# A change to a kernel

A Trainium2 kernel in Tile. Each change is traced through the code before it is run; then its result is given, and at the end why.

## The inputs

From the reference program:

~~~python
D_MODEL = 1024
BATCH = 1
SEQ = 1024
DEPTH = 1
N_MEM = 256
D_MIX = D_MODEL
ML_HEADS = 4
ML_DH = D_MIX // 2 // ML_HEADS
ML_W = ML_HEADS * ML_DH
ML_CHUNK = 64
CONV_W = 4
FX_HEADS = 8
FX_DH = (D_MIX - ML_W) // FX_HEADS
FX_W = FX_HEADS * FX_DH
Q_BLOCK = 128
X_HEADS = 4
X_DH = D_MODEL // X_HEADS
D_FF = 4 * D_MODEL
EPS = 1e-6
IN_SIZES = (2 * ML_W, ML_W, ML_W, ML_HEADS, ML_HEADS, FX_W, FX_W, FX_W, FX_HEADS)
IN_COLS = 4 * ML_W + 2 * ML_HEADS + 3 * FX_W + FX_HEADS
kernel_name = "hymba_mlstm_fox_hybrid"
_drawn_inputs = setup_inputs
def setup_inputs(seed: int = 0) -> dict:
    key = jax.random.key(seed)
    ks = jax.random.split(key, 24)
    f32 = jnp.float32
    def w(k, shape, fan_in):
        return jax.random.normal(k, shape, f32) * (fan_in ** -0.5)
    def gain(k, shape):
        return 1.0 + 0.1 * jax.random.normal(k, shape, f32)
    def small(k, shape):
        return 0.01 * jax.random.normal(k, shape, f32)
    return {
        "x": jax.random.normal(ks[0], (BATCH, SEQ, D_MODEL), f32),
        "mem": jax.random.normal(ks[1], (BATCH, N_MEM, D_MODEL), f32),
        "ln1": gain(ks[2], (DEPTH, D_MODEL)),
        "w_in": w(ks[3], (DEPTH, D_MODEL, IN_COLS), D_MODEL),
        "ml_conv_w": w(ks[4], (DEPTH, CONV_W, 2 * ML_W), CONV_W),
        "ml_conv_b": small(ks[5], (DEPTH, 2 * ML_W)),
        "ml_b_i": small(ks[6], (DEPTH, ML_HEADS)),
        "ml_b_f": 3.0 + 0.1 * jax.random.normal(ks[7], (DEPTH, ML_HEADS), f32),
        "ml_norm": gain(ks[8], (DEPTH, ML_W)),
        "fx_b_f": 3.0 + 0.1 * jax.random.normal(ks[9], (DEPTH, FX_HEADS), f32),
        "w_out": w(ks[10], (DEPTH, D_MIX, D_MODEL), D_MIX),
        "ln_x": gain(ks[11], (DEPTH, D_MODEL)),
        "ln_mem": gain(ks[12], (DEPTH, D_MODEL)),
        "w_xq": w(ks[13], (DEPTH, D_MODEL, D_MODEL), D_MODEL),
        "w_xkv": w(ks[14], (DEPTH, D_MODEL, 2 * D_MODEL), D_MODEL),
        "w_xo": w(ks[15], (DEPTH, D_MODEL, D_MODEL), D_MODEL),
        "ln2": gain(ks[16], (DEPTH, D_MODEL)),
        "w_ff1": w(ks[17], (DEPTH, D_MODEL, D_FF), D_MODEL),
        "w_ff2": w(ks[18], (DEPTH, D_FF, D_MODEL), D_FF),
        "ln_f": gain(ks[19], (D_MODEL,)),
    }
def setup_inputs(seed=0):
    import zlib
    import numpy as np
    out = dict(_drawn_inputs(seed))
    spreads = {}
    factors = {'ml_conv_b': 8.0,
     'ml_b_i': 64.0,
     'ml_b_f': 30.192,
     'fx_b_f': 31.696,
     'ln_x': 5.23,
     'ln_mem': 3.704}
    for name, (base, spread) in spreads.items():
        noise = np.random.default_rng([zlib.crc32(name.encode()), seed]).standard_normal(out[name].shape)
        drawn = base * np.exp(spread * noise) if base else spread * noise
        out[name] = __import__('jax').numpy.asarray(drawn.astype(out[name].dtype))
    for name, factor in factors.items():
        out[name] = (out[name] * factor).astype(out[name].dtype)
    return out
~~~

## The kernel

This version passes the check below. Parts that the changes do not touch are left out, as marked.

~~~python
from contextlib import ExitStack
import numpy as np
import concourse.bass as bass
import concourse.tile as tile
from concourse import mybir
from concourse._compat import with_exitstack
F32 = mybir.dt.float32
F32R = mybir.dt.float32r
AF = mybir.ActivationFunctionType
ALU = mybir.AluOpType
PSUM = bass.MemoryType.PSUM
DRAM = bass.MemoryType.DRAM
P = 128
T = 1024
TH = 512
D = 1024
KT = D // P
NM = 256
MLH = 4
FXH = 8
FXD = 64
XH = 4
DFF = 4096
KX = 1
CA, CB = {0: (2, 2), 1: (1, 2), 2: (1, 4)}[KX]
EPS = 1e-6
BIG = 1e30
def log1p_poly(degree=11):
    n = 400
    t = np.cos(np.pi * (np.arange(n) + 0.5) / n)
    x = (t + 1) / 2
    c = np.polynomial.chebyshev.Chebyshev.fit(x, np.log1p(x) / x, degree - 1, domain=[0, 1])
    return [float(v) for v in c.convert(kind=np.polynomial.Polynomial).coef[::-1]]
@with_exitstack
def hybrid_layer(ctx: ExitStack, tc: tile.TileContext, a: dict, out: bass.AP):
    nc = tc.nc
    v, s, g = nc.vector, nc.scalar, nc.gpsimd
    pool = ctx.enter_context(tc.tile_pool(name="sb", bufs=1))
    psum = ctx.enter_context(tc.tile_pool(name="ps", bufs=1, space=PSUM))
    dram = ctx.enter_context(tc.tile_pool(name="dr", bufs=1, space=DRAM))
    count = [0]
    def name(tag):
        count[0] += 1
        return f"{tag}_{count[0]}"
    def sb(tag, shape, bufs, dt=F32):
        return pool.tile(shape, dt, tag=tag, name=name(tag), bufs=bufs)
    def act(dt=F32R):
        return sb("act", [P, 8, TH], 7, dt)
    def quarters(dt=F32):
        t = act(dt).rearrange("p (i a) b -> p i (a b)", i=4)
        return [t[:, i] for i in range(4)]
    BUFS = dict(a=1, b=2, c=2, d=2, e=2, f=2, p=2, y=1)
    def w4(shape=(P, 1024), dt=F32):
        t = sb("w4", [P, 1024], 5, dt)[: shape[0]]
        return t.rearrange("p (a b) -> p a b", b=shape[2]) if len(shape) == 3 else t
    def z4():
        return sb("z4", [P, T + 3], 2)
    def w2(tag, n=512, dt=F32, p=P):
        return sb("r_" + tag, [P, 512], BUFS[tag], dt)[:p, :n]
    def col(tag, n=1, bufs=3):
        return sb("c_" + tag, [P, 8], bufs)[:, :n]
    PBUFS = dict(sc=3, mm=1, m2=1, tp=2, ov=1)
    def ps_tile(tag):
        return psum.tile([P, 512], F32, tag=tag, name=name(tag), bufs=PBUFS[tag])
    def sc():
        return ps_tile("sc")
    def tp():
        return ps_tile("tp")
    def ov_():
        return ps_tile("ov")
    turn = [0]
    banks = ["mm", "tp", "m2", "tp"]
    def mm():
        tag = banks[turn[0] % len(banks)]
        turn[0] += 1
        return ps_tile(tag)
    def const(n, shape, dt=F32):
        return pool.tile(shape, dt, tag=n, name=n, bufs=1)
# ... lines 79 to 92 left out
    vec = const("vec", [P, a["vec"].shape[1]])
    def split(hi, lo, src, scale=None):
        if scale is None:
            s.activation(hi, src, AF.Copy)
            return v.tensor_tensor(out=lo, in0=src, in1=hi.bitcast(F32), op=ALU.subtract)
        else:
            s.activation(hi, src, AF.Copy, scale=scale)
            return v.scalar_tensor_tensor(out=lo, in0=src, scalar=scale, in1=hi.bitcast(F32), op0=ALU.mult, op1=ALU.subtract)
    aid = [v]
    spare = {}
    def rotate(*tags):
        spare[tags] = spare.get(tags, -1) + 1
        return w2(tags[spare[tags] % len(tags)])
    def weights(src, n=1024):
        return weight_parts(weight_load(src, n))
    def weight_load(src, n=1024):
        raw = sb("wr", [P, 1024], 2)[:, :n]
        load(raw, src)
        return raw
    def weight_parts(raw):
        n = raw.shape[1]
        hi = sb("wh", [P, 1024], 3, F32R)[:, :n]
        lo = sb("wl", [P, 1024], 3, F32R)[:, :n]
        parts = 2 if aid[0] is g else 1
        for i in range(parts):
            c = slice(i * n // parts, (i + 1) * n // parts)
            s.activation(hi[:, c], raw[:, c], AF.Copy)
        for i in range(parts):
            c = slice(i * n // parts, (i + 1) * n // parts)
            (v if i else aid[0]).tensor_tensor(out=lo[:, c], in0=raw[:, c], in1=hi[:, c].bitcast(F32), op=ALU.subtract)
        return hi, lo
    def mm3(ps, w, x, first, last, more=False):
        nc.tensor.matmul(ps, w[1], x[0], start=first, stop=False, skip_group_check=more)
        nc.tensor.matmul(ps, w[0], x[1], start=False, stop=False, skip_group_check=more)
        nc.tensor.matmul(ps, w[0], x[0], start=False, stop=last, skip_group_check=more)
    def both(pair, f):
        return f(pair[0]), f(pair[1])
    def rsqrt_cols(out_, sums, scale, n):
        var = col("var", n)
        v.tensor_scalar(out=var, in0=sums, scalar1=scale, scalar2=EPS, op0=ALU.mult, op1=ALU.add)
        y = col("y", n)
        g.tensor_tensor(out=y, in0=var, in1=half[:, :n], op=ALU.pow)
        t = col("t", n)
        v.tensor_tensor(out=t, in0=y, in1=y, op=ALU.mult)
        v.tensor_tensor(out=t, in0=t, in1=var, op=ALU.mult)
        v.tensor_scalar(out=t, in0=t, scalar1=-0.5, scalar2=1.5, op0=ALU.mult, op1=ALU.add)
        v.tensor_tensor(out=out_, in0=y, in1=t, op=ALU.mult)
    def spread(ps, cols, n):
        for t in range(n):
            nc.tensor.matmul(ps[:, t * P : (t + 1) * P], cols[:, t : t + 1].broadcast_to([P, P]), ident, start=True, stop=True)
    def sum_cols(ps, src, n):
        for t in range(n):
            nc.tensor.matmul(ps[:, t : t + 1], src[:, t * P : (t + 1) * P], ones, start=True, stop=True)
    def square_sum(acc, x, first, by=s, add=v):
        sq = acc if first else w2("c")[:, : x.shape[-1]]
        if by is s:
            s.activation(sq, x, AF.Square)
        else:
            by.tensor_tensor(out=sq, in0=x, in1=x, op=ALU.mult)
        if not first:
            add.tensor_tensor(out=acc, in0=sq, in1=acc, op=ALU.add)
    def rsqrt_row(acc, r, nt, parts=1, bank=None):
        bank = bank or ov_
        ps = bank()
        for t in range(nt):
            for e in range(parts):
                at = (e * nt + t) * P
                nc.tensor.matmul(ps[:, t : t + 1], acc[:, at : at + P], ones, start=e == 0, stop=e == parts - 1)
        rsqrt_cols(r, ps[:, :nt], 1.0 / D, nt)
        rb = bank()
        spread(rb, r, nt)
        return rb[:, : nt * P]
    row = const("row", [P, T])
    rcol = const("rcol", [P, 8])
    def proj(w, x, tiles, kn=KT, order=None, into=None):
        wv = both(w, lambda t: t.rearrange("p (k c) -> p k c", k=kn))
        for half, n in order or [(hf, n) for n in range(tiles) for hf in range(2)]:
            ps = mm() if into is None else into
            for k in range(kn):
                mm3(ps, both(wv, lambda t: t[:, k, n * P : (n + 1) * P]), both(x[half], lambda t: t[:, k]), k == 0, k == kn - 1)
            yield n, half, ps
    VEC = {}
    at = 0
    for n_, w_ in (("ln1", 8), ("ln_x", 8), ("ln_mem", 8), ("ln2", 8), ("ln_f", 8), ("conv_w", 32), ("conv_b", 8), ("ml_norm", 4), ("b_i", 1), ("b_f", 1)):
        VEC[n_] = at
        at += w_
    load(vec, a["vec"])
    kxd = dram.tile([XH, P, 2, 2, NM], F32, name="kxd")
    vxd = dram.tile([XH, P, 2, 2, NM], F32, name="vxd")
    hmd = dram.tile([P, 2, KT, NM], F32, name="hmd")
# ... lines 183 to 198 left out
    def mem_keys(hm, n):
        w = both(weights(a["w_xk"][n]), lambda t: t.rearrange("p (k c) -> p k c", k=KT))
        ps = mm()
        for k in range(KT):
            mm3(ps[:, :NM], both(w, lambda t: t[:, k]), (hm[:, 0, k], hm[:, 1, k]), k == 0, k == KT - 1)
        lo = w2("p", NM)
        with tc.high_priority():
            v.tensor_tensor(out=lo, in0=ps[:, :NM], in1=row_m, op=ALU.mult)
        hi = w2("p", NM, F32R)
        split(hi, lo.bitcast(F32R), lo)
        load(kxd[n // 2, :, 0, n % 2], hi.bitcast(F32))
        load(kxd[n // 2, :, 1, n % 2], lo)
    def mem_values(hm, hd):
        ws = [both(weights(a["w_xv"][hd, i]), lambda t: t.rearrange("p (k c) -> p k c", k=4)) for i in range(2)]
        for t in range(2):
            ps = mm()[:, :NM]
            for k in range(KT):
                x = (hm[:, 0, k, t * P : (t + 1) * P], hm[:, 1, k, t * P : (t + 1) * P])
                mm3(ps, x, both(ws[k // 4], lambda z: z[:, k % 4]), k == 0, k == KT - 1)
            o = w2("p", dt=F32R).rearrange("p (e c) -> p e c", e=2)
            with tc.high_priority():
                split(o[:, 0], o[:, 1], ps, rcol_m[:, t : t + 1])
            load(vxd[hd, :, :, t], o.bitcast(F32))
# ... lines 222 to 225 left out
    mlqk = dram.tile([MLH, P, 4, T], F32, name="mlqk")
    ogd = dram.tile([MLH, P, T], F32, name="ogd")
    mvd = dram.tile([MLH, P, 8, 2 * P], F32, name="mvd")
    fvd = dram.tile([FXH, P, 8, 2 * FXD], F32, name="fvd")
    fqk = dram.tile([2, 2, 4, P, T], F32, name="fqk")
    def values_sink(dst, n, dim):
        def sink(t, c, ps):
            o = rotate("b", "a", "d", "e", "f").bitcast(F32R).rearrange("p (h e c) -> p h e c", h=n, e=2)
            split(o[:, :, 0], o[:, :, 1], ps.rearrange("p (h c) -> p h c", h=n), rcol[:, t : t + 1])
            load(dst[n * c : n * c + n, :, t].rearrange("h p c -> p h c"), o.bitcast(F32).rearrange("p h e c -> p h (e c)"))
        return sink
    mv_sink = values_sink(mvd, 2, P)
    fv_sink = values_sink(fvd, 4, FXD)
    def load_x(hf, i):
        for k in range(4 * i, 4 * i + 4):
            load(xs[hf][k], a["x"][:, k, hf * TH : hf * TH + TH])
    def load_x(hf, k):
        load(xs[hf][k], a["x"][:, k, hf * TH : hf * TH + TH])
# ... lines 244 to 256 left out
    def cut_x(hf, k):
        split(h[hf][0][:, k], h[hf][1][:, k], xs[hf][k], vec[:, VEC["ln1"] + k :][:, 0:1])
    def first_values(hf, k, t):
        w = both(ws[k // 4], lambda z: z[:, k % 4 * 256 : k % 4 * 256 + 256])
        mm3(tiles[hf][t], both(h[hf], lambda z: z[:, k, t * P : (t + 1) * P]), w, k == 0, k == KT - 1)
    def factors(hf):
        s.activation(row[:, hf * TH : hf * TH + TH], rsqrt_row(accs[hf], rcol[:, 4 * hf : 4 * hf + 4], 4), AF.Copy)
    for k in range(KT):
        c = slice(k % 4 * 256, k % 4 * 256 + 256)
        s.activation(ws[k // 4][0][:, c], raws[k // 4][:, c], AF.Copy)
        (g if k % 2 == 0 and k else v).tensor_tensor(out=ws[k // 4][1][:, c], in0=raws[k // 4][:, c], in1=ws[k // 4][0][:, c].bitcast(F32), op=ALU.subtract)
        cut_x(0, k)
        square_sum(accs[0], xs[0][k], k == 0, g if k % 2 else s)
        for t in range(4):
            first_values(0, k, t)
# ... lines 272 to 285 left out
    GW = 12
# ... lines 287 to 292 left out
    for hf in range(2):
        ps = mm()
        for k in range(KT):
            for p_ in (1, 0):
                nc.tensor.matmul(ps, wg[:, k], h[hf][p_][:, k], start=k == 0 and p_ == 1, stop=k == KT - 1 and p_ == 0)
        sl = slice(hf * TH, hf * TH + TH)
        for dst, q0, b in ((ii, 0, "b_i"), (lf, 64, "b_f")):
# ... lines 300 to 304 left out
    s.activation(e, lf, AF.Abs)
    s.activation(e, e, AF.Exp, scale=-1.0)
    poly = log1p_poly()
    v.tensor_scalar(out=q, in0=e, scalar1=poly[0], scalar2=poly[1], op0=ALU.mult, op1=ALU.add)
# ... lines 309 to 324 left out
    rows = dram.tile([MLH, T], F32, name="rows")
# ... lines 326 to 328 left out
    for dst, src in ((gcol, rel), (emc, top)):
        tps = ov_()
        for j in range(8):
            nc.tensor.transpose(tps[:, j * MLH : (j + 1) * MLH], src[0:MLH, j * P : (j + 1) * P], ident[:MLH, :MLH])
        s.activation(dst.rearrange("p a b -> p (a b)"), tps[:, : 8 * MLH], AF.Copy if dst is gcol else AF.Exp, scale=1.0 if dst is gcol else -1.0)
    decay = dram.tile([2, 2, GW, T], F32, name="decay")
    cut = (w4(dt=F32R)[:GW], w4(dt=F32R)[:GW])
# ... lines 336 to 339 left out
    def token_major(w_src, sink, cs=(0, 1)):
        for c in cs:
            ws = [both(weights(w_src[c, i]), lambda t: t.rearrange("p (k c) -> p k c", k=4)) for i in range(2)]
            for t in range(8):
                hf, tt = divmod(t, 4)
                ps = mm()[:, 0:256]
                for k in range(KT):
                    x = both(h[hf], lambda z: z[:, k, tt * P : (tt + 1) * P])
                    mm3(ps, x, both(ws[k // 4], lambda z: z[:, k % 4]), k == 0, k == KT - 1)
                sink(t, c, ps)
    def conv_silu(n, dst):
# ... lines 351 to 353 left out
        for _, hf, ps in proj(w, h, 1):
# ... lines 355 to 360 left out
        t = z[:, 0:T]
        s.activation(t, y, AF.Tanh, scale=0.5)
        v.scalar_tensor_tensor(out=y, in0=t, scalar=1.0, in1=y, op0=ALU.add, op1=ALU.mult)
        hi, lo = w4(dt=F32R), w4(dt=F32R)
# ... lines 365 to 367 left out
    def fx_project(which, n):
        w = weights(a["w_in"][12 + 4 * which + n])
        for _, hf, ps in proj(w, h, 1):
            lo = w2("p")
            v.scalar_tensor_tensor(out=lo, in0=ps, scalar=1.0 if which else FXD ** -0.5, in1=row[:, hf * TH : hf * TH + TH], op0=ALU.mult, op1=ALU.mult)
            hi = w2("p", dt=F32R)
            split(hi, lo.bitcast(F32R), lo)
            load(fqk[which, 0, n, :, hf * TH : hf * TH + TH], hi.bitcast(F32))
            load(fqk[which, 1, n, :, hf * TH : hf * TH + TH], lo)
    def ml_gate(hd):
        og = w4()
        for _, hf, ps in proj(weights(a["w_in"][8 + hd]), h, 1):
            o = og[:, hf * TH : hf * TH + TH]
            v.tensor_tensor(out=o, in0=ps, in1=row[:, hf * TH : hf * TH + TH], op=ALU.mult)
            s.activation(o, o, AF.Tanh, scale=0.5)
        load(ogd[hd], og)
    token_major(a["w_mv"], mv_sink, (1,))
    token_major(a["w_fv"], fv_sink)
    mem_prepare()
    for hd in range(MLH):
        conv_silu(hd, mlqk[hd, :, 0:2])
        fx_project(0, hd)
        fx_project(1, hd)
        conv_silu(MLH + hd, mlqk[hd, :, 2:4])
        ml_gate(hd)
    mix = dram.tile([2, 2, P, KT, TH], F32, name="mix")
    class Head:
        def __init__(self, hd):
            self.hd = hd
        def load(self):
            hd = self.hd
            t = act()
            for i in range(4):
                load(t[:, 2 * i : 2 * i + 2].rearrange("p a b -> p (a b)").bitcast(F32), mlqk[hd, :, i])
            qk = [t[:, 2 * i : 2 * i + 2].rearrange("p a b -> p (a b)") for i in range(4)]
            self.q, self.k = qk[:2], qk[2:]
            mv = [sb(t, [P, 1024], 3, F32R) for t in ("wh", "wl")]
            for i in range(2):
                load(mv[i].bitcast(F32), mvd[hd, :, 4 * i : 4 * i + 4].rearrange("p t c -> p (t c)"))
            self.mv = [mv[j // 4][:, j % 4 * 256 : j % 4 * 256 + 256] for j in range(8)]
            self.dens, self.sqs = col("dens", 8), col("sqs", 8)
            self.nums = []
        def state(self):
            hd, k = self.hd, self.k
            cols = col("m", 8, 1)
            m0, self.m1, self.n, wc = (cols[:, i:j] for i, j in ((0, 1), (1, 2), (2, 3), (4, 8)))
            load(m0, rows[hd : hd + 1, TH - 1 : TH].broadcast_to([P, 1]))
            s.activation(wc, gcol[:, 0:4, hd], AF.Exp, bias=m0)
            v.tensor_scalar(out=wc, in0=wc, scalar1=float(P) ** -0.5, scalar2=None, op0=ALU.mult)
            v.tensor_scalar(out=self.m1, in0=m0, scalar1=-1.0, scalar2=None, op0=ALU.mult)
            kf = w2("c")
            g.tensor_tensor(out=kf, in0=k[0][:, :TH].bitcast(F32), in1=k[1][:, :TH].bitcast(F32), op=ALU.add)
            kt = mm()
            for j in range(4):
                nc.tensor.transpose(kt[:, j * P : (j + 1) * P], kf[:, j * P : (j + 1) * P], ident)
            kw = w2("c")
            v.tensor_tensor(
                out=kw.rearrange("p (j c) -> p j c", j=4),
                in0=kt.rearrange("p (j c) -> p j c", j=4),
                in1=wc.rearrange("p (j o) -> p j o", o=1).broadcast_to([P, 4, P]),
                op=ALU.mult,
            )
            kh, kl = w2("d", dt=F32R), w2("e", dt=F32R)
            split(kh, kl, kw)
            ps = mm()
            for j in range(4):
                for t in (kl, kh):
                    nc.tensor.matmul(ps[:, 0:256], t[:, j * P : (j + 1) * P], self.mv[j], start=j == 0 and t is kl, stop=j == 3 and t is kh)
            for j in range(4):
                nc.tensor.matmul(ps[:, 256:257], kw[:, j * P : (j + 1) * P], ones, start=j == 0, stop=j == 3, skip_group_check=True)
            c32 = w2("c", P)
            s.activation(c32, ps[:, P : 2 * P], AF.Copy)
            v.tensor_tensor(out=c32, in0=ps[:, 0:P], in1=c32, op=ALU.add)
            c2 = w2("y", 2 * P, F32R)
            self.c = c2[:, 0:P], c2[:, P:]
            v.tensor_copy(self.n, ps[:, 256:257])
            split(*self.c, c32)
        def carry(self):
            hd, q = self.hd, self.q
            e = w2("c")
            load(e, rows[hd : hd + 1, TH:].broadcast_to([P, TH]))
            s.activation(e, e, AF.Exp, bias=self.m1)
            ps = mm()
            mm3(ps, self.c, both(q, lambda t: t[:, TH:]), True, True)
            num, den = w2("f"), w2("b")
            v.tensor_tensor(out=num, in0=ps, in1=e, op=ALU.mult)
            g.tensor_tensor(out=den, in0=q[0][:, TH:].bitcast(F32), in1=q[1][:, TH:].bitcast(F32), op=ALU.add)
            v.scalar_tensor_tensor(out=den, in0=den, scalar=self.n, in1=e, op0=ALU.mult, op1=ALU.mult)
            self.num1, self.den1 = num, den
        def half(self, hf):
            hd, q, k = self.hd, self.q, self.k
            nmb = w2("a")
            load(nmb, rows[hd : hd + 1, hf * TH : hf * TH + TH].broadcast_to([P, TH]))
            num = ps_tile("mm")
            acc = self.den1 if hf else w2("b")
            last = 4 * hf + 3
            for j in range(4 * hf, last + 1):
                d0 = j - 4 * hf
                c0 = min(d0 * P, 256)
                sp = ps_tile("m2")
                ks = both(k, lambda z: z[:, j * P : (j + 1) * P])
                mm3(sp[:, c0:], ks, both(q, lambda z: z[:, hf * TH + c0 : hf * TH + TH]), True, True)
                wt = acc if j == 0 else w2("c")
                s.activation(wt[:, c0:], nmb[:, c0:], AF.Exp, bias=gcol[:, j, hd : hd + 1])
                n_ = d0 * P + P - c0
                g.affine_select(out=wt[:, c0 : c0 + n_], in_=wt[:, c0 : c0 + n_], pattern=[[1, n_]], compare_op=ALU.is_ge, fill=0.0, base=c0 - d0 * P, channel_multiplier=-1)
                v.scalar_tensor_tensor(out=wt[:, c0:], in0=sp[:, c0:], scalar=float(P) ** -0.5, in1=wt[:, c0:], op0=ALU.mult, op1=ALU.mult)
                wh, wl = w2("d", dt=F32R), w2("e", dt=F32R)
                split(wh[:, c0:], wl[:, c0:], wt[:, c0:])
                if j:
                    g.tensor_tensor(out=acc[:, c0:], in0=wt[:, c0:], in1=acc[:, c0:], op=ALU.add)
                vj = self.mv[j]
                mm3(num[:, c0:], (vj[:, :P], vj[:, P:]), (wh[:, c0:], wl[:, c0:]), d0 == 0, j == last)
                yield
            sq = w2("c")
            if hf:
                nsb = self.num1
                v.tensor_tensor(out=nsb, in0=num, in1=nsb, op=ALU.add)
                s.activation(sq, nsb, AF.Square)
            else:
                nsb = w2("f")
                s.activation(nsb, num, AF.Copy)
                s.activation(sq, num, AF.Square)
            ps = ps_tile("m2")
            sum_cols(ps[:, 0:4], acc, 4)
            sum_cols(ps[:, 4:8], sq, 4)
            s.activation(self.dens[:, 4 * hf : 4 * hf + 4], ps[:, 0:4], AF.Abs)
            v.tensor_copy(self.sqs[:, 4 * hf : 4 * hf + 4], ps[:, 4:8])
            self.nums.append(nsb)
        def close(self):
            hd, dens, sqs, fac = self.hd, self.dens, self.sqs, col("fac", 8)
            og = w4()
            load(og, ogd[hd])
            v.tensor_tensor(out=dens, in0=dens, in1=emc[:, :, hd], op=ALU.max)
            rd = col("rd", 8)
            v.reciprocal(rd, dens)
            v.tensor_tensor(out=sqs, in0=sqs, in1=rd, op=ALU.mult)
            v.tensor_tensor(out=sqs, in0=sqs, in1=rd, op=ALU.mult)
            rsqrt_cols(fac, sqs, 1.0 / P, 8)
            v.tensor_tensor(out=fac, in0=fac, in1=rd, op=ALU.mult)
            for hf in range(2):
                fb = mm()
                spread(fb, fac[:, 4 * hf : 4 * hf + 4], 4)
                y = self.nums[hf]
                v.scalar_tensor_tensor(out=y, in0=y, scalar=vec[:, VEC["ml_norm"] + hd : VEC["ml_norm"] + hd + 1], in1=fb, op0=ALU.mult, op1=ALU.mult)
                v.scalar_tensor_tensor(out=y, in0=og[:, hf * TH : hf * TH + TH], scalar=1.0, in1=y, op0=ALU.add, op1=ALU.mult)
                yh, yl = w2("y", dt=F32R), y.bitcast(F32R)
                split(yh, yl, y, 0.5)
                load(mix[hf, 0, :, hd], yh.bitcast(F32))
                load(mix[hf, 1, :, hd], yl.bitcast(F32))
    stacks = []
    for _ in range(2):
        t = act().rearrange("p a b -> p (a b)").rearrange("p (i c) -> p i c", i=4)
        g.memset(t[0:FXD, 2:4].bitcast(F32), 0.0)
        g.memset(t[32:34, 2].bitcast(F32), 1.0)
        g.memset(t[0:2, 3].bitcast(F32), 1.0)
        stacks.append(t)
    def fx_load(hd):
        n, e = divmod(hd, 2)
        hs = stacks[hd % 2]
        rng = slice(e * FXD, e * FXD + FXD)
        lo_, up = slice(0, FXD), slice(FXD, P)
        for rows_, i, which, part in ((lo_, 0, 0, 0), (up, 0, 0, 1), (lo_, 1, 1, 0), (up, 1, 1, 0), (up, 2, 0, 0), (up, 3, 1, 1)):
            load(hs[rows_, i].bitcast(F32), fqk[which, part, n, rng, :])
        for at_, i, sign in ((0, 2, 0), (32, 3, 1)):
            load(hs[at_ : at_ + 2, i].bitcast(F32), decay[sign, :, MLH + hd, :])
    fvs = {}
    def fv_load(hd):
        fvs[hd] = w4((P, 8, P), F32R)
        load(fvs[hd].bitcast(F32), fvd[hd])
    def fx_scores(hd, hf):
        pt = act(F32).rearrange("p a b -> p (a b)").rearrange("p (i c) -> p i c", i=4)
        return pt, fx_score_tiles(hd, hf, pt)
    def fx_score_tiles(hd, hf, pt):
        qs, kh, qs2, kl = (stacks[hd % 2][:, i] for i in range(4))
        for d in range(4):
            i = 4 * hf + d
            wid = (i + 1) * P
            it = slice(i * P, (i + 1) * P)
            mxs, dens, fac = col("mx", 2), col("den", 2), col("rden", 2)
            parts = [(c0, min(c0 + 512, wid)) for c0 in range(0, wid, 512)]
            for e, (c0, c1) in enumerate(parts):
                sp = sc()
                c2 = max(c1, c0 + 256)
                nc.tensor.matmul(sp[:, : c2 - c0], qs2[:, it], kl[:, c0:c2], start=True, stop=False)
                nc.tensor.matmul(sp[:, : c2 - c0], qs[:, it], kh[:, c0:c2], start=False, stop=c1 < wid)
                if c1 == wid:
                    nc.tensor.matmul(sp[:, c1 - c0 - P : c1 - c0], identb, causal, start=False, stop=True)
                v.tensor_reduce(out=mxs[:, e : e + 1], in_=sp[:, : c1 - c0], axis=mybir.AxisListType.X, op=ALU.max, negate=True)
                s.activation(pt[:, d, c0:c1], sp[:, : c1 - c0], AF.Exp, bias=mxs[:, e : e + 1], accum_out=dens[:, e : e + 1])
            if hf:
                m = col("t", 1)
                v.tensor_tensor(out=m, in0=mxs[:, 0:1], in1=mxs[:, 1:2], op=ALU.min)
                s.activation(fac, mxs, AF.Exp, scale=-1.0, bias=m)
                v.tensor_tensor(out=dens, in0=dens, in1=fac, op=ALU.mult)
                v.tensor_tensor(out=dens[:, 0:1], in0=dens[:, 0:1], in1=dens[:, 1:2], op=ALU.add)
                v.reciprocal(dens[:, 0:1], dens[:, 0:1])
                v.tensor_scalar(out=fac, in0=fac, scalar1=dens[:, 0:1], scalar2=None, op0=ALU.mult)
            else:
                v.reciprocal(fac[:, 0:1], dens[:, 0:1])
            for e, (c0, c1) in enumerate(parts):
                g.tensor_scalar(out=pt[:, d, c0:c1], in0=pt[:, d, c0:c1], scalar1=fac[:, e : e + 1], scalar2=1.0, op0=ALU.mult, op1=ALU.mult)
            yield
    def fx_values(hd, hf, pt, om):
        rng = slice(hd % 2 * FXD, hd % 2 * FXD + FXD)
        last = 4 * hf + 3
        ov = ov_()
        for j in range(last + 1):
            d0 = max(0, j - 4 * hf)
            c0 = min(d0 * P, 256)
            ps = tp()
            for d in range(d0, 4):
                nc.tensor.transpose(ps[:, d * P : (d + 1) * P], pt[:, d, j * P : (j + 1) * P], ident)
# ... lines 581 to 588 left out
            nc.tensor.matmul(ov[:, c0:], vt, ph[:, c0:], start=False, stop=j == last)
            yield
        t = w2("p")
        s.activation(t[0:FXD], ov[FXD:], AF.Copy)
        v.tensor_tensor(out=om[rng, hf * TH : hf * TH + TH], in0=ov[0:FXD], in1=t[0:FXD], op=ALU.add)
    x1d = dram.tile([2, P, KT, TH], F32, name="x1d")
    def mix_load(k0, k1, hf):
        t = act().rearrange("p (e k) c -> p e k c", e=2)
        for p_ in range(2):
            load(t[:, p_, : k1 - k0].bitcast(F32), mix[hf, p_, :, k0:k1])
        return [(t[:, 0, k], t[:, 1, k]) for k in range(k1 - k0)]
    def mix_tile(k, hf):
        t = w2("b", dt=F32R), w2("c", dt=F32R)
        for p_ in range(2):
            load(t[p_].bitcast(F32), mix[hf, p_, :, k])
        return t
    def out_proj(w_src, src, hf, sink):
        kn = len(src)
        per = w_src.shape[2] // (kn * P)
        for n in range(KT):
            if n % per == 0:
                w = both(weights(w_src[n // per], kn * per * P), lambda t: t.rearrange("p (k c) -> p k c", k=kn))
            at_ = n % per * P
            ps = mm()
            for k in range(kn):
                mm3(ps, both(w, lambda t: t[:, k, at_ : at_ + P]), src[k], k == 0, k == kn - 1)
            sink(n, hf, ps)
            yield
    def half_sink(n, hf, ps):
        t = rotate("p", "a")
        load(t, a["x"][:, n, hf * TH : hf * TH + TH])
        with tc.high_priority():
            v.tensor_tensor(out=t, in0=ps, in1=t, op=ALU.add)
        load(x1d[hf, :, n], t)
    banks[:] = ["mm", "m2"]
    fx_load(0)
    fv_load(0)
    fx_load(1)
    fv_load(1)
    heads = [Head(hd) for hd in range(MLH)]
    heads[0].load()
    heads[1].load()
    def first_half(hd):
        heads[hd].state()
        yield
        yield from heads[hd].half(0)
    def second_half(hd):
        heads[hd].carry()
        yield
        yield from heads[hd].half(1)
        if hd + 2 < MLH:
            heads[hd + 2].load()
        yield
        heads[hd].close()
    def memory():
        hm = act().rearrange("p a b -> p (a b)").rearrange("p (e k c) -> p e k c", e=2, k=KT)
        load(hm.bitcast(F32), hmd)
        for n in range(8):
            mem_keys(hm, n)
            yield
        for n in range(XH):
            mem_values(hm, n)
            yield
    def first_out():
        for hf in range(2):
            src = mix_load(0, MLH, hf) + [mix_tile(k, hf) for k in range(MLH, MLH + KX)]
            yield from out_proj(a["w_out_a"], src, hf, half_sink)
    mem_steps, out_steps = memory(), first_out()
    def some(steps, n):
        for _ in range(n):
            if next(steps, 0) == 0:
                return
    def merged(*threads):
        done = [0] * len(threads)
        while any(done[i] < n for i, (_, n) in enumerate(threads)):
            i = min((i for i in range(len(threads)) if done[i] < threads[i][1]), key=lambda i: (done[i] + 0.5) / threads[i][1])
            done[i] += 1
            if next(threads[i][0], 0) == 0:
                done[i] = threads[i][1]
    def fx_group(hd, hf, pt, om):
        yield from fx_values(hd, hf, pt, om)
        if hd % 2:
            o = om[:, hf * TH : hf * TH + TH]
            hi, lo = w2("y", dt=F32R), o.bitcast(F32R)
            split(hi, lo, o)
            load(mix[hf, 0, :, MLH + hd // 2], hi.bitcast(F32))
            load(mix[hf, 1, :, MLH + hd // 2], lo.bitcast(F32))
    SIDE = "AB.AB.AB.AB....."
    groups = [(hd, hf) for hd in range(FXH) for hf in range(2)]
    pt, steps = fx_scores(*groups[0])
    some(steps, 9)
    ml = 0
    for at, (hd, hf) in enumerate(groups):
        if hd % 2 == 0 and hf == 0:
            om = z4()[:, :T]
        threads = [(fx_group(hd, hf, pt, om), 9 if hf else 5)]
        if at + 1 < len(groups):
            pt, steps = fx_scores(*groups[at + 1])
            threads.append((steps, 5))
        if SIDE[at] in "AB":
            threads.append(((first_half if SIDE[at] == "A" else second_half)(ml), 7))
            ml += SIDE[at] == "B"
        elif at < 11:
            threads.append((mem_steps, 3))
        else:
            if at == 11:
                threads.append((mem_steps, 4))
            threads.append((out_steps, 2))
        merged(*threads)
        if hf and hd + 2 < FXH:
            fx_load(hd + 2)
            fv_load(hd + 2)
    some(out_steps, 99)
    aid[0] = v
    banks[:] = ["mm", "tp", "m2", "tp"]
    mix_fx = [mix_load(MLH + KX, KT, hf) for hf in range(2)]
    h2 = []
    mix_done = []
    for hf in range(2):
        hi, lo = act(), act()
        acc = w2("b")
        def full_sink(n, hf, ps):
            t = rotate("p", "d", "e")
            load(t, x1d[hf, :, n])
            v.tensor_tensor(out=t, in0=ps, in1=t, op=ALU.add)
            done = load(x1d[hf, :, n], t)
            if hf == 0 and n == KT - 1:
                mix_done.append(done)
            split(hi[:, n], lo[:, n], t, vec[:, VEC["ln_x"] + n :][:, 0:1])
            square_sum(acc, t, n == 0, add=g)
        some(out_proj(a["w_out_b"], mix_fx[hf], hf, full_sink), 99)
        s.activation(row[:, hf * TH : hf * TH + TH], rsqrt_row(acc, col("r", 4), 4), AF.Copy)
        h2.append((hi, lo))
    def cross_head(hd, hf, oh, ol):
        kx, vx = w4(dt=F32R), w4(dt=F32R)
# ... lines 724 to 728 left out
        for kk in range(2):
            t = [rotate(*tags).bitcast(F32R) for tags in ((("b",), ("c",)), (("p",), ("a", "y")))[kk]]
            for _, _, ps in proj(weights(a["w_xq"][2 * hd + kk]), h2, 1, order=[(hf, 0)], into=sc()):
                qf = w2("f")
                v.scalar_tensor_tensor(out=qf, in0=ps, scalar=1.0 / 16.0, in1=row[:, hf * TH : hf * TH + TH], op0=ALU.mult, op1=ALU.mult)
                split(*t, qf)
            q.append(t)
        pts = [(w2("d", dt=F32R), w2("e", dt=F32R)) for _ in range(2)]
        pr = z4()[:, :T].rearrange("p (i c) -> p i c", i=4)
        den, rden, mxc = col("den", 4), col("rden", 4), col("mx", 4)
        sps = [sc().rearrange("p (i c) -> p i c", i=2) for _ in range(2)]
        for i in range(4):
# ... lines 741 to 762 left out
    for hf in range(2):
        oh, ol = act(), act()
        for hd in range(XH):
            cross_head(hd, hf, oh, ol)
        os_.append((oh, ol))
    x2d = dram.tile([P, KT // 2, 2, 2, TH], F32, name="x2d")
    banks[:] = ["mm", "tp", "m2", "tp"]
    room = [t[:, c : c + TH] for t in (w4() for _ in range(5)) for c in (0, TH)] + [w2(t) for t in ("d", "e", "f") * 2]
    ys, rbs = [room[4:12], room[12:] + room[:4]], []
    for hf in range(2):
# ... lines 773 to 781 left out
        if hf == 0:
            rbs.append(rsqrt_row(acc, col("r", 4), 4))
    NB = 8
    ORDER = ("11", "t1", "t3", "t2", "21", "t4", "22")
    right = [dram.tile([7, P, 2, 2, TH], F32, name=f"right{b}") for b in range(NB - 1)]
    plain = dram.tile([4, P, 2, 2, TH], F32, name="plain")
    cycle = ("sc", "mm", "tp", "sc", "m2", "tp", "sc", "ov")
    def bank():
        turn[0] += 1
        return ps_tile(cycle[turn[0] % 8])
    def sub(out_, x, y, by=v):
        by.tensor_tensor(out=out_, in0=x, in1=y, op=ALU.subtract)
    def h_tile():
        t = act()
        return t[:, 0:4], t[:, 4:8]
    H = {c: h_tile() for c in ("11", "21")}
    def raw_pair(p_, n0, n1):
        raws = [sb("wr", [P, 1024], 2) if p_ % 2 else z4()[:, :1024] for _ in range(2)]
        for raw, n in zip(raws, (n0, n1)):
            load(raw, a["w_ff1"][n])
        return raws
# ... lines 803 to 805 left out
    def left_up(p_, group):
# ... lines 807 to 812 left out
        if group == 0:
            h22, l22 = (w2(t, dt=F32R) for t in ("bc" if p_ else "ay"))
            split(h22, l22, x22)
            cuts[p_, 4] = both((h22, l22), lambda t: t.rearrange("p (k c) -> p k c", k=4))
# ... lines 817 to 825 left out
    RIGHTS = {1: "11", 2: "21", 5: "t1", 6: "t2", 3: "22", 7: "t3", 4: "t4"}
    NP = len(todo)
    both_of = lambda p_: [(q_, i) for i in RIGHTS for q_ in (p_, p_ + 1)]
    jobs = both_of(0)
    for p_ in range(2, NP - 2):
        jobs += [(p_, 1)] + ([(p_ - 1, 4)] if p_ > 2 else []) + [(p_, i) for i in (5, 2, 6, 3, 7)]
    jobs += [(NP - 2, 1), (NP - 3, 4)] + both_of(NP - 2)[1:]
    GROUP = {1: 0, 2: 0, 5: 1, 6: 1, 7: 2, 3: 2}
    first = {}
    for at, (p_, i) in enumerate(jobs):
        if i in GROUP:
            first.setdefault((p_, GROUP[i]), at)
    prep = sorted(first, key=first.get)
    LEAD = 5
    def prepare(at):
        while prep and first[prep[0]] <= at + LEAD:
            left_up(*prep.pop(0))
    def cut_h(c, hf, ks=range(4)):
        k0 = 4 if c in ("21", "22", "t4") else 0
        for k in ks:
            ins = split(H[c][0][:, k], H[c][1][:, k], ys[hf][k0 + k])
        return ins
    def scale_h(hf, ks):
        for k in ks:
            v.scalar_tensor_tensor(out=ys[hf][k], in0=ys[hf][k], scalar=vec[:, VEC["ln2"] + k : VEC["ln2"] + k + 1], in1=rbs[hf], op0=ALU.mult, op1=ALU.mult)
# ... lines 851 to 875 left out
    def squared(x, y):
        s.activation(x, y, AF.Relu)
        s.activation(x, x, AF.Square)
    class Pair:
        def __init__(self, p_):
            self.p_ = p_
            self.u = {}
        def add(self, out_, ps, x):
            v.tensor_tensor(out=out_, in0=ps, in1=x, op=ALU.add)
        def run(self, i, l):
            r = H[RIGHTS[i]]
# ... lines 887 to 890 left out
            for k in range(4):
                mm3(ps, both(l, lambda t: t[:, k]), both(r, lambda t: t[:, k]), i in (1, 5, 6) and k == 0, k == 3, True)
            u = self.u
            if i == 1:
                self.p1 = w2("p") if 1 < self.p_ < NP - 2 else row[:, TH * (self.p_ % 2) :][:, :TH]
                s.activation(self.p1, ps, AF.Copy)
            elif i == 2:
                u["11"] = rotate("a", "y") if self.p_ > 1 else w2("p")
                squared(u["11"], ps)
            elif i == 5:
# ... lines 901 to 903 left out
            elif i in (6, 3):
                if "12" not in u:
                    u["12"] = w2("f")
                    self.add(u["12"], ps, self.p1)
                else:
                    self.add(u["12"], ps, u["12"])
                    squared(u["12"], u["12"])
# ... lines 911 to 917 left out
    def put(dst, x):
        hi = rotate("d", "e").bitcast(F32R)
        split(hi, x.bitcast(F32R), x)
        load(dst[0], hi.bitcast(F32))
        load(dst[1], x)
# ... lines 923 to 927 left out
        def one():
            sub(t1, u12, u11)
            put(to("11"), u11)
        def two():
            x = w4()
            t[2], t[4] = x[:, :TH], x[:, TH:]
            sub(t[2], u22, t1)
            sub(u12, u22, u12, g)
            put(to("t1"), t1)
        def four():
            sub(t[4], t[2], u21)
            put(to("22"), u22)
        return [one, two, lambda: put(to("t3"), u12), four, lambda: put(to("21"), u21), lambda: put(to("t2"), t[2]), lambda: put(to("t4"), t[4])]
    def put_plain(k, pair):
        f = lambda i, hf: lambda: put([plain[2 * i + k, :, p_, hf] for p_ in range(2)], pair.u[f"{i + 1}{hf + 1}"])
        return [f(i, hf) for hf in range(2) for i in range(2)]
    rbs.append(rsqrt_row(acc, col("r", 4), 4, bank=sc))
    start_up()
    pairs = {}
    later = []
    for at, (p_, i) in enumerate(jobs):
        prepare(at)
        if later:
            later.pop(0)()
        pair = pairs.setdefault(p_, Pair(p_))
        pair.run(i, cuts.pop((p_, i)))
        if i == 4:
            b, k = todo[p_][:2]
            later += put_right(b, k, pair) if b < NB - 1 else put_plain(k, pair)
            del pairs[p_]
    for f in later:
        f()
    after = [None]
    def left(src):
        q = sb("wr", [P, 1024], 2)
        after[0] = load(q, src)
        q = q.rearrange("p (q c) -> p q c", q=4)
        q21, q11, q12, q22 = (q[:, i] for i in range(4))
        sums = z4()[:, :1024].rearrange("p (q c) -> p q c", q=4)
        s1, s2, s3, s4 = (sums[:, i] for i in range(4))
        for o, x, y, op in ((s1, q21, q22, ALU.add), (s2, s1, q11, ALU.subtract), (s3, q11, q21, ALU.subtract), (s4, s2, q12, ALU.subtract)):
            g.tensor_tensor(out=o, in0=x, in1=y, op=op)
        hq, lq = (w4(dt=F32R)[:, :768].rearrange("p (q c) -> p q c", q=3) for _ in range(2))
        split(hq, lq, q[:, 1:])
        hs, ls = (sb(t, [P, 1024], 3, F32R).rearrange("p (q c) -> p q c", q=4) for t in ("wh", "wl"))
        split(hs, ls, sums)
        f = lambda hi, lo, i: both((hi, lo), lambda t: t[:, i].rearrange("p (k c) -> p k c", k=2))
        return {1: f(hq, lq, 0), 2: f(hq, lq, 1), 3: f(hs, ls, 3), 4: f(hq, lq, 2), 5: f(hs, ls, 0), 6: f(hs, ls, 1), 7: f(hs, ls, 2)}
    SEVEN = (1, 5, 7, 6, 2, 4, 3)
    def rights(b, at):
        t = act()
        n = min(2, 7 - at)
        for e in range(n):
            load(t[:, 4 * e : 4 * e + 4].bitcast(F32), right[b][at + e].rearrange("p e k c -> p (e k) c"))
        return {SEVEN[at + e]: (t[:, 4 * e : 4 * e + 2], t[:, 4 * e + 2 : 4 * e + 4]) for e in range(n)}
    x2 = []
    def x2_load(m):
        if m % 2 == 0:
            x2.append(act(F32).rearrange("p (m i h) c -> p m i h c", m=2, i=2))
        load(x2[m // 2][:, m % 2], x2d[:, m])
    steps = [(b, m) for b in range(NB - 1) for m in range(4)]
# ... lines 989 to 995 left out
    def distances(op, m):
        x = x2[m // 2][:, m % 2]
        for i, hf in ((0, 1), (1, 0)):
            g.tensor_tensor(out=x[:, i, hf], in0=x[:, i, hf], in1=x[:, 1, 1], op=op)
    for at, (b, m) in enumerate(steps):
        now = lefts
        if m == 0:
            r_now, r = r, {}
        if at + 1 < len(steps):
            b1, m1 = steps[at + 1]
            lefts = left(a["w_ff2q"][b1, m1])
        with tc.issue_after(after[0].ins):
            if at < 3:
                x2_load(at + 1)
            if b + 1 < NB - 1:
                for i in ((), (), (0,), (2, 4, 6))[m]:
# ... lines 1012 to 1017 left out
        for i, of, y, op in ((1, 1, x22, ALU.add), (5, 5, x22, ALU.add), (7, 7, x22, ALU.add), (6, 6, x22, ALU.add), (2, 1, x11, ALU.add), (4, 5, x21, ALU.subtract), (3, 7, x12, ALU.subtract)):
# ... lines 1019 to 1021 left out
            for k in range(2):
                mm3(ps, both(now[i], lambda t: t[:, k]), both(r_now[i], lambda t: t[:, k]), of == i and k == 0, k == 1, True)
            v.tensor_tensor(out=y, in0=y, in1=ps, op=op)
        if b == NB - 2:
            distances(ALU.add, m)
    us = []
    for i in range(2):
        t = act()
        for e in range(2):
            load(t[:, 4 * e : 4 * e + 4].bitcast(F32), plain[2 * i + e].rearrange("p e h c -> p (e h) c"))
            us.append(both((0, 2), lambda z: t[:, 4 * e + z : 4 * e + z + 2].rearrange("p h c -> p (h c)")))
    w = {}
    ends = []
    def finish(acc, hf, c0, wid, parts):
        rb = rsqrt_row(acc, col("r", wid // P), wid // P, parts, bank)
        at_ = slice(hf * TH + c0, hf * TH + c0 + wid)
        s.activation(row[:, at_], rb, AF.Copy)
        for k in range(0, KT, 2):
            y = x2[k // 4][:, k // 2 % 2, :, hf, c0 : c0 + wid]
            by, rb_ = (v, rb) if k < (6 if c0 else 4 if hf else 0) else (g, row[:, at_])
            by.tensor_tensor(out=y, in0=y, in1=rb_.rearrange("p (o c) -> p o c", o=1).broadcast_to([P, 2, wid]), op=ALU.mult)
            load(out[:, k : k + 2, hf * TH + c0 : hf * TH + c0 + wid], y)
    for hf, c0, c1, order in ((0, 0, TH, range(KT)), (1, 0, 256, range(KT)), (1, 256, TH, (6, 7, 4, 5, 2, 3, 0, 1))):
        wid = c1 - c0
        parts = 1 if wid == TH else 2
        acc = w2("b")
        for n in order:
# ... lines 1049 to 1054 left out
            v.tensor_tensor(out=y, in0=ps, in1=y, op=ALU.add)
            if n == order[-1] and parts == 2:
                s.activation(acc[:, wid:], y, AF.Square)
            else:
                square_sum(acc[:, :wid], y, n == order[0])
            s.activation(y, y, AF.Copy, scale=vec[:, VEC["ln_f"] + n :][:, 0:1])
            if hf == 0 or c0 == 0 and n < 2:
                if n % 2:
                    del w[n // 2]
            if ends and n == order[1]:
                finish(*ends.pop())
        ends.append((acc, hf, c0, wid, parts))
    finish(*ends.pop())
def _layout(i):
    f = lambda n: np.asarray(i[n])
    fm = lambda x: np.ascontiguousarray(x.T.reshape(8, 128, -1).transpose(1, 0, 2))
    vc = lambda x: x.reshape(-1, 128).T
    w_in = f("w_in")[0]
# ... lines 1073 to 1085 left out
    return {
        "x": fm(f("x")[0]),
        "mem": fm(f("mem")[0]),
        "vec": np.ascontiguousarray(vec),
        "w_gate": np.ascontiguousarray(np.concatenate([part(3), part(4), part(8)], axis=1).reshape(8, 128, 16).transpose(1, 0, 2)),
# ... lines 1091 to 1103 left out
def kernel(**inputs):
    import concourse.bacc as _bacc
    from concourse.bass_utils import run_bass_kernel_spmd as _run
    arrays = _layout(inputs)
    nc = _bacc.Bacc("TRN2", target_bir_lowering=False, num_devices=1)
    aps = {n: nc.dram_tensor(n, x.shape, mybir.dt.from_np(x.dtype), kind="ExternalInput").ap() for n, x in arrays.items()}
    out = nc.dram_tensor("out", [P, KT, T], F32, kind="ExternalOutput").ap()
    with tile.TileContext(nc, schedule_with_timeline_sim=True) as tc:
        hybrid_layer(tc, aps, out)
    r = _run(nc, [arrays], core_ids=[0])
    y = r.results[0]["out"]
    return np.ascontiguousarray(y.transpose(2, 1, 0)).reshape(1, T, D)
~~~

## The check

Each version is built for the chip and then run in the instruction-level simulator with its race detector on. The run must end, and the outputs must be finite and agree with the reference within bounds. A version can fail by a data race, a semaphore race, a deadlock, NaN or inf, wrong values, a read of memory that it has not written, or a refusal by the build. The simulator fills memory that was never written with NaN and refuses most reads of bytes that still belong to an earlier tile. Tile gives a tile its slot at its first write; tiles of one tag take their slots in the order in which the code first writes them, while other ready work may be reordered; a deadlock over slots is found when the kernel is built.

## Change 1, to the kernel above

~~~diff
--- before.py
+++ after.py
@@ -128,10 +128,14 @@
     def both(pair, f):
         return f(pair[0]), f(pair[1])
     def rsqrt_cols(out_, sums, scale, n):
+        for _ in rsqrt_steps(out_, sums, scale, n):
+            pass
+    def rsqrt_steps(out_, sums, scale, n):
         var = col("var", n)
         v.tensor_scalar(out=var, in0=sums, scalar1=scale, scalar2=EPS, op0=ALU.mult, op1=ALU.add)
         y = col("y", n)
         g.tensor_tensor(out=y, in0=var, in1=half[:, :n], op=ALU.pow)
+        yield
         t = col("t", n)
         v.tensor_tensor(out=t, in0=y, in1=y, op=ALU.mult)
         v.tensor_tensor(out=t, in0=t, in1=var, op=ALU.mult)
@@ -405,7 +409,7 @@
             for i in range(2):
                 load(mv[i].bitcast(F32), mvd[hd, :, 4 * i : 4 * i + 4].rearrange("p t c -> p (t c)"))
             self.mv = [mv[j // 4][:, j % 4 * 256 : j % 4 * 256 + 256] for j in range(8)]
-            self.dens, self.sqs = col("dens", 8), col("sqs", 8)
+            self.dens, self.sqs = col("dens", 8, 2), col("sqs", 8, 2)
             self.nums = []
         def state(self):
             hd, k = self.hd, self.k
@@ -417,6 +421,7 @@
             v.tensor_scalar(out=self.m1, in0=m0, scalar1=-1.0, scalar2=None, op0=ALU.mult)
             kf = w2("c")
             g.tensor_tensor(out=kf, in0=k[0][:, :TH].bitcast(F32), in1=k[1][:, :TH].bitcast(F32), op=ALU.add)
+            yield
             kt = mm()
             for j in range(4):
                 nc.tensor.transpose(kt[:, j * P : (j + 1) * P], kf[:, j * P : (j + 1) * P], ident)
@@ -429,6 +434,7 @@
             )
             kh, kl = w2("d", dt=F32R), w2("e", dt=F32R)
             split(kh, kl, kw)
+            yield
             ps = mm()
             for j in range(4):
                 for t in (kl, kh):
@@ -447,6 +453,7 @@
             e = w2("c")
             load(e, rows[hd : hd + 1, TH:].broadcast_to([P, TH]))
             s.activation(e, e, AF.Exp, bias=self.m1)
+            yield
             ps = mm()
             mm3(ps, self.c, both(q, lambda t: t[:, TH:]), True, True)
             num, den = w2("f"), w2("b")
@@ -495,16 +502,17 @@
             v.tensor_copy(self.sqs[:, 4 * hf : 4 * hf + 4], ps[:, 4:8])
             self.nums.append(nsb)
         def close(self):
-            hd, dens, sqs, fac = self.hd, self.dens, self.sqs, col("fac", 8)
+            hd, dens, sqs, fac = self.hd, self.dens, self.sqs, col("fac", 8, 2)
             og = w4()
             load(og, ogd[hd])
             v.tensor_tensor(out=dens, in0=dens, in1=emc[:, :, hd], op=ALU.max)
-            rd = col("rd", 8)
+            rd = col("rd", 8, 2)
             v.reciprocal(rd, dens)
             v.tensor_tensor(out=sqs, in0=sqs, in1=rd, op=ALU.mult)
             v.tensor_tensor(out=sqs, in0=sqs, in1=rd, op=ALU.mult)
-            rsqrt_cols(fac, sqs, 1.0 / P, 8)
+            yield from rsqrt_steps(fac, sqs, 1.0 / P, 8)
             v.tensor_tensor(out=fac, in0=fac, in1=rd, op=ALU.mult)
+            yield
             for hf in range(2):
                 fb = mm()
                 spread(fb, fac[:, 4 * hf : 4 * hf + 4], 4)
@@ -515,6 +523,7 @@
                 split(yh, yl, y, 0.5)
                 load(mix[hf, 0, :, hd], yh.bitcast(F32))
                 load(mix[hf, 1, :, hd], yl.bitcast(F32))
+                yield
     stacks = []
     for _ in range(2):
         t = act().rearrange("p a b -> p (a b)").rearrange("p (i c) -> p i c", i=4)
@@ -556,7 +565,7 @@
                 v.tensor_reduce(out=mxs[:, e : e + 1], in_=sp[:, : c1 - c0], axis=mybir.AxisListType.X, op=ALU.max, negate=True)
                 s.activation(pt[:, d, c0:c1], sp[:, : c1 - c0], AF.Exp, bias=mxs[:, e : e + 1], accum_out=dens[:, e : e + 1])
             if hf:
-                m = col("t", 1)
+                m = col("fm", 1)
                 v.tensor_tensor(out=m, in0=mxs[:, 0:1], in1=mxs[:, 1:2], op=ALU.min)
                 s.activation(fac, mxs, AF.Exp, scale=-1.0, bias=m)
                 v.tensor_tensor(out=dens, in0=dens, in1=fac, op=ALU.mult)
@@ -629,17 +638,15 @@
     heads[0].load()
     heads[1].load()
     def first_half(hd):
-        heads[hd].state()
+        yield from heads[hd].state()
         yield
         yield from heads[hd].half(0)
     def second_half(hd):
-        heads[hd].carry()
+        yield from heads[hd].carry()
         yield
         yield from heads[hd].half(1)
         if hd + 2 < MLH:
             heads[hd + 2].load()
-        yield
-        heads[hd].close()
     def memory():
         hm = act().rearrange("p a b -> p (a b)").rearrange("p (e k c) -> p e k c", e=2, k=KT)
         load(hm.bitcast(F32), hmd)
@@ -685,15 +692,15 @@
         if at + 1 < len(groups):
             pt, steps = fx_scores(*groups[at + 1])
             threads.append((steps, 5))
+        if at and SIDE[at - 1] == "B":
+            threads.append((heads[ml - 1].close(), 5))
         if SIDE[at] in "AB":
-            threads.append(((first_half if SIDE[at] == "A" else second_half)(ml), 7))
+            threads.append(((first_half if SIDE[at] == "A" else second_half)(ml), 8))
             ml += SIDE[at] == "B"
         elif at < 11:
             threads.append((mem_steps, 3))
         else:
-            if at == 11:
-                threads.append((mem_steps, 4))
-            threads.append((out_steps, 2))
+            threads.append((mem_steps, 4) if at == 11 else (out_steps, 2))
         merged(*threads)
         if hf and hd + 2 < FXH:
             fx_load(hd + 2)
~~~

### Trace

1. Hunks, in order.
- `rsqrt_cols` becomes a loop over a new generator `rsqrt_steps`, with a yield after the GpSimd `pow`; tags c_var, c_y, c_t.
- `Head.load`: `dens` and `sqs` go from 3 slots to 2.
- `state`: yields after `kf` (tag c) and after `split(kh, kl, kw)` (tags d, e, c).
- `carry`: a yield after the Exp of `e` (tag c).
- `close`: `fac` and `rd` get 2 slots; it becomes a generator with yields; it holds `og` (w4), var and y over them.
- `fx_score_tiles`: `m` moves from tag c_t to a new tag c_fm.
- `first_half` and `second_half` use `yield from`; `close` leaves `second_half`.
- Group loop: `close` is a thread of 5 in the group after a "B"; ML threads get 8; group 11 gets mem steps only.

2. Is every generator driven to its end? `merged` stops a thread at its count, so an undercount would drop code.
- `first_half`: two yields in `state`, one of its own, four in `half(0)` (j=0..3), then the tail with `sum_cols`. That is 7 yields, so the eighth `next` runs the tail. The count is 8.
- `second_half`: one in `carry`, one of its own, four in `half(1)` (j=4..7). The seventh `next` runs the tail and `heads[hd + 2].load()`. 8 is enough.
- `close`: the `rsqrt_steps` yield, the yield after `fac`, one per hf. That is 4 yields; the fifth `next` ends it. The count is 5.
- A plain yield gives None, and `None == 0` is False, so `next(threads[i][0], 0) == 0` ends a thread only when it is exhausted.

3. Does `rsqrt_cols` still emit everything for its other callers? `for _ in rsqrt_steps(...): pass` runs past the yield to the last `tensor_tensor(out=out_...)`. The emitted instructions are the same, in the same order.

4. Is the right head closed, each once? SIDE = "AB.AB.AB.AB....." has B at 1, 4, 7, 10, so closes fall at 2, 5, 8, 11. At group 1 `ml` becomes 1, so group 2 closes `heads[0]`; group 5 finds ml=2 and closes head 1; group 11 finds ml=4 and closes head 3. For at=0 the test `if at and` avoids SIDE[-1]. Each of these groups is ".", so no A runs beside a close.

5. Can the next head take bytes that the delayed close still needs? Tag f has 2 slots. Head 0 fills them with `nsb` (group 0 tail) and `num` (group 1); close 0 reads both in group 2. Head 1's `nsb = w2("f")` comes in the group 3 tail, emitted after close 0 is complete. The same holds for closes at 5 and 8 before A at 6 and 9. In group 11 nothing of ML follows.
For `dens`, head 2's tile is made by `load()` at the end of group 1, before close 0, but its first write is in the group 6 tail. With 2 slots, head 2 reuses head 0's, whose last read was in group 2. The order of first writes is heads 0, 1, 2, 3, as in the code. `fac` and `rd` have one live tile at a time.

6. Could tag y, with one slot, form a cycle? `c2 = w2("y", 2 * P, F32R)` lives from `state` to the `mm3` of `carry`.
- Group 0: c2(0), freed in group 1. Group 2: close 0 takes y twice, the second after the first's store; `fx_group` (1,0) also takes y near its end. None is held over a yield as far as emitted reads go.
- Group 3: `state` reaches c2(1) on its third `next`, at ratio 2.5/8 = 0.31, and `fx_group` takes y on its ninth, 8.5/9 = 0.94. So the fx tile follows c2 and waits for `carry(1)` in group 4. `carry(1)` needs c, f and b slots, a bank and `self.c`; none comes from that fx split, which only feeds `mix`.
- Group 6/7: c2(2), then fx (3,0), waits for `carry(2)` likewise. Group 9/10: c2(3) is freed by carry's second step, before fx (5,0) takes y late.
No wait runs back to its own holder.

7. What is held over the new yields, and is it starved? `kf` occupies one of 2 c slots and is read by the transposes after the yield; `kw` takes the other. `c32` as third waits for `kf`, whose transposes are already emitted. After the second yield kh, kl, kw are held, and their matmuls need a bank from `mm()`. No PSUM tile is held there: `kt` is read by the `kw` multiply before the yield. The printed fx threads use only sc, tp and ov. The lines of `fx_values` that make `ph` are left out, so their tags are not judged; even a wait on a d or e slot there would wait for matmuls that do not depend on `fx_values`.
`e` in `carry` holds one c slot and is used on the next step.

8. Banks when `close` runs beside mem steps: `fb = mm()` and the `mm()` of `mem_keys` alternate "mm" and "m2", one slot each. Each `ps` and `fb` is read in the step that writes it, before a yield. In A and B groups nothing but the head itself now uses "mm" while `num` holds it, so removing `close` from B takes nothing needed away. TensorE, VectorE and ScalarE accesses to one bank of a tile are ordered by dependencies that Tile tracks.

9. w4 has 5 slots. In group 2 fvs[1], fvs[2] and `og` are live: three, apart from what the left-out lines of `fx_values` take. The mem steps printed use wr, wh, wl, p, and act for `hm`. wh/wl order: `Head.load` still precedes the next mem step.

10. Group 11 and after. Mem steps: 3+3+3 at 2, 5, 8, then 4 at 11, total 13, which is 12 yields and the end; unchanged. Out steps start at 12, 2 each for four groups, and `some(out_steps, 99)` finishes the 16. The first `mix_load(0, MLH, 0)` reads `mix[..., 3]`, which close 3 stores in group 11, emitted earlier, so the read has its producer. Had `out_steps` stayed in group 11, it could have been traced before that store; the new else line shuts this out. `rotate` counters see the same number of calls.

11. Space and legality. Four tags lose one 32-byte column tile each, 128 bytes; c_fm adds 3 × 32 = 96. The total falls by 32 bytes per partition. Every `m` use keeps its name: `tensor_tensor(out=m...)` writes it before `bias=m` reads it. No operand changes engine or memory; the GpSimd `pow` still reads SBUF `var`, which the Trainium skill's PSUM rules require of GpSimd.

12. Weighing. The steps found regrouped emission with the same arithmetic, and every producer still ahead of its reader. The riskiest new access is close's late read of `self.nums`, which share the two f slots with the next head; the "." after each "B" in SIDE, with count 5, closes it. The residue is the unseen part of `fx_values` and slot waits in the scheduler. The forecast is a pass.

Verdict before the run: it passes the check (chance of passing: 86 in 100).

### Result

The version passed the check.

## Why change 1 passed

A near version produced NaN or inf:

~~~text
NonfiniteError: mix_2797 has 65536 nan elements, 25%
~~~

From that version to this one:

~~~diff
--- before.py
+++ after.py
@@ -701,7 +701,5 @@
             threads.append((mem_steps, 3))
         else:
-            if at == 11:
-                threads.append((mem_steps, 4))
-            threads.append((out_steps, 2))
+            threads.append((mem_steps, 4) if at == 11 else (out_steps, 2))
         merged(*threads)
         if hf and hd + 2 < FXH:
~~~

The change could most easily have broken at group 11. Head 3's `close()`, which stores `mix[hf, p_, :, 3]`, is moved out of `second_half` (group 10) into a thread of group 11. `first_out` begins with `mix_load(0, MLH, 0)`, which reads slices 0 to 3. `(mem_steps, 4) if at == 11 else (out_steps, 2)` keeps `out_steps` out of that group, so it starts at 12, after `merged` has run all five steps of `close`.

The near version also appended `(out_steps, 2)` at 11. By the key `(done[i] + 0.5) / threads[i][1]`, its first step comes at 0.25, while `close` stores hf 0 only on its third step, at 0.5. The load was therefore traced before its store, so no dependency made it wait.

The message fits. `mix[hf, p_, :, k0:k1]` with four slices is 128 × 4 × 512 = 262144 elements; one slice is 65536, 25%. The message names `mix` but not the slice; head 3 follows from the count and the order, since the closes of heads 0 to 2 were traced whole in groups 2, 5 and 8.

The rule comes from the code and the check: a read of a DRAM tile traced before its only writer gets unwritten memory, which the simulator fills with NaN. In the original kernel `close` ended inside group 10, so `out_steps` at 11 was safe.

The trace in hindsight. The forecast was right. Step 10 decided it: it names `mix[..., 3]`, the store in group 11 and "the new else line shuts this out", which is what the near version's NaN shows. Step 12 ranked the shared f slots as the riskiest access instead; the near version broke at the `mix` read. 

The recounts hold: 8 and 5 thread steps, 13 mem steps, 16 out steps, 32 bytes saved. Step 7 left the tags of `fx_values` open because its lines are left out; the pass settles that doubt for the build and the simulator. A run on a chip is not run.

To carry over. When a generator that stores to a DRAM tile is moved to a later interleaved group, compare the step at which each thread of that group first reads the tile with the step that stores it, since a load traced before its store is not made to wait.
